# Fourier phase: PSUM working banks become one five-bank ring, and the output-side transposes become pairs of 64-row transposes

A Trainium2 kernel in Tile, reviewed for correctness before it was run.

## The reference

~~~python
import math
import jax, jax.numpy as jnp
from jax import lax
import numpy as np
D_MODEL = 1024
BATCH = 1
SEQ = 2048
DEPTH = 2
DEC_BATCH = 1
DEC_SEQ = 512
PAST_LEN = 128
HEAD_DIM = 64
N_HEADS = D_MODEL // HEAD_DIM
N_KV_HEADS = N_HEADS // 4
GROUP = N_HEADS // N_KV_HEADS
ATTN_WIDTH = N_HEADS * HEAD_DIM
KV_WIDTH = N_KV_HEADS * HEAD_DIM
ATTN_IN_WIDTH = 2 * ATTN_WIDTH + 2 * KV_WIDTH
WINDOW = 128
BLOCK = 128
NUM_BUCKETS = 32
MAX_DISTANCE = 128
N_FGROUPS = 4
FGROUP_CH = D_MODEL // N_FGROUPS
FOURIER_WIDTH = D_MODEL
RMS_EPS = 1e-6
N_MIXERS = 2
N_ATTN_LAYERS = (DEPTH + 1) // 2
N_FOURIER_LAYERS = DEPTH // 2
kernel_name = "hybrid_window_gqa_fnet_encoder"
def rmsnorm(x, g):
    xf = x.astype(jnp.float32)
    inv = lax.rsqrt(jnp.mean(xf * xf, axis=-1, keepdims=True) + RMS_EPS)
    return (xf * inv * g.astype(jnp.float32)).astype(x.dtype)
def t5_bucket_np(rel):
    half = NUM_BUCKETS // 2
    n = -rel
    ret = (n < 0).astype(np.int32) * half
    n = np.abs(n)
    max_exact = half // 2
    is_small = n < max_exact
    large = max_exact + (np.log(np.maximum(n, 1) / max_exact) / math.log(MAX_DISTANCE / max_exact)
                         * (half - max_exact)).astype(np.int32)
    large = np.minimum(large, half - 1)
    return (ret + np.where(is_small, n, large)).astype(np.int32)
def band_windows(t, nb):
    b = t.shape[0]
    tp = jnp.pad(t, ((0, 0), (BLOCK, BLOCK), (0, 0), (0, 0)))
    tb = tp.reshape(b, nb + 2, BLOCK, t.shape[2], t.shape[3])
    return jnp.concatenate([tb[:, :-2], tb[:, 1:-1], tb[:, 2:]], axis=2)
def banded_gqa_with_sink(q, k, v, rel_bias, sink):
    b, s = q.shape[0], q.shape[1]
    nb = s // BLOCK
    qb = q.reshape(b, nb, BLOCK, N_KV_HEADS, GROUP, HEAD_DIM)
    kw = band_windows(k, nb)
    vw = band_windows(v, nb)
    qi = np.arange(BLOCK)[:, None]
    kj = np.arange(3 * BLOCK)[None, :]
    rel = kj - BLOCK - qi
    band = np.abs(rel) <= WINDOW
    kpos = (np.arange(nb)[:, None] - 1) * BLOCK + np.arange(3 * BLOCK)[None, :]
    valid = (kpos >= 0) & (kpos < s)
    mask = jnp.asarray(band[None, :, :] & valid[:, None, :])
    bucket = jnp.asarray(t5_bucket_np(rel))
    bias = rel_bias.astype(jnp.float32)[bucket]
    bias = jnp.transpose(bias, (2, 0, 1)).reshape(N_KV_HEADS, GROUP, BLOCK, 3 * BLOCK)
    scale = HEAD_DIM ** -0.5
    scores = jnp.einsum('bnqhgd,bnkhd->bnhgqk', qb, kw).astype(jnp.float32) * scale + bias
    scores = jnp.where(mask[None, :, None, None, :, :], scores, -jnp.inf)
    sk = sink.astype(jnp.float32).reshape(N_KV_HEADS, GROUP)[None, None, :, :, None, None]
    m = jnp.maximum(jnp.max(scores, axis=-1, keepdims=True), sk)
    p = jnp.exp(scores - m)
    denom = jnp.sum(p, axis=-1, keepdims=True) + jnp.exp(sk - m)
    p = p / denom
    o = jnp.einsum('bnhgqk,bnkhd->bnqhgd', p, vw.astype(jnp.float32))
    return o.reshape(b, s, ATTN_WIDTH).astype(q.dtype)
def attention_layer(x, g, w_in, w_out, sink, rel_bias):
    b, s, _ = x.shape
    h = rmsnorm(x, g)
    z = h @ w_in
    q = z[..., :ATTN_WIDTH].reshape(b, s, N_HEADS, HEAD_DIM)
    k = z[..., ATTN_WIDTH:ATTN_WIDTH + KV_WIDTH].reshape(b, s, N_KV_HEADS, HEAD_DIM)
    v = z[..., ATTN_WIDTH + KV_WIDTH:ATTN_WIDTH + 2 * KV_WIDTH].reshape(b, s, N_KV_HEADS, HEAD_DIM)
    gate = z[..., ATTN_WIDTH + 2 * KV_WIDTH:]
    o = banded_gqa_with_sink(q, k, v, rel_bias, sink)
    return x + (o * jax.nn.silu(gate)) @ w_out
def fourier_layer(x, g, w_gate, w_out):
    b, s, d = x.shape
    h = rmsnorm(x, g)
    hg = h.astype(jnp.float32).reshape(b, s, N_FGROUPS, FGROUP_CH)
    f = jnp.fft.fftn(hg, axes=(1, 3), norm="ortho").real
    f = f.reshape(b, s, d).astype(x.dtype)
    gate = h @ w_gate
    return x + (f * jax.nn.silu(gate)) @ w_out
def trunk(x, rel_bias, attn_norm, attn_w_in, attn_w_out, attn_sink,
          fourier_norm, fourier_w_gate, fourier_w_out, final_norm):
    for i in range(DEPTH):
        j = i // N_MIXERS
        if i % N_MIXERS == 0:
            x = attention_layer(x, attn_norm[j], attn_w_in[j], attn_w_out[j], attn_sink[j], rel_bias)
        else:
            x = fourier_layer(x, fourier_norm[j], fourier_w_gate[j], fourier_w_out[j])
    return rmsnorm(x, final_norm)
def setup_inputs(seed: int = 0) -> dict:
    key = jax.random.key(seed)
    ks = jax.random.split(key, 12)
    f32 = jnp.float32
    return {
        "x_prompt": jax.random.normal(ks[0], (BATCH, SEQ, D_MODEL), f32),
        "x_sample": jax.random.normal(ks[1], (DEC_BATCH, DEC_SEQ, D_MODEL), f32),
        "rel_bias": 0.5 * jax.random.normal(ks[2], (NUM_BUCKETS, N_HEADS), f32),
        "attn_norm": 1.0 + 0.02 * jax.random.normal(ks[3], (N_ATTN_LAYERS, D_MODEL), f32),
        "attn_w_in": jax.random.normal(ks[4], (N_ATTN_LAYERS, D_MODEL, ATTN_IN_WIDTH), f32) * D_MODEL ** -0.5,
        "attn_w_out": jax.random.normal(ks[5], (N_ATTN_LAYERS, ATTN_WIDTH, D_MODEL), f32) * ATTN_WIDTH ** -0.5,
        "attn_sink": 0.5 * jax.random.normal(ks[6], (N_ATTN_LAYERS, N_HEADS), f32),
        "fourier_norm": 1.0 + 0.02 * jax.random.normal(ks[7], (N_FOURIER_LAYERS, D_MODEL), f32),
        "fourier_w_gate": jax.random.normal(ks[8], (N_FOURIER_LAYERS, D_MODEL, FOURIER_WIDTH), f32) * D_MODEL ** -0.5,
        "fourier_w_out": jax.random.normal(ks[9], (N_FOURIER_LAYERS, FOURIER_WIDTH, D_MODEL), f32) * FOURIER_WIDTH ** -0.5,
        "final_norm": 1.0 + 0.02 * jax.random.normal(ks[10], (D_MODEL,), f32),
    }
def reference(x_prompt, x_sample, rel_bias, attn_norm, attn_w_in, attn_w_out, attn_sink,
              fourier_norm, fourier_w_gate, fourier_w_out, final_norm):
    y_prompt = trunk(x_prompt, rel_bias, attn_norm, attn_w_in, attn_w_out, attn_sink,
                     fourier_norm, fourier_w_gate, fourier_w_out, final_norm)
    y_sample = trunk(x_sample, rel_bias, attn_norm, attn_w_in, attn_w_out, attn_sink,
                     fourier_norm, fourier_w_gate, fourier_w_out, final_norm)
    return (y_prompt, y_sample)
_drawn_inputs = setup_inputs
def setup_inputs(seed=0):
    import zlib
    import numpy as np
    out = dict(_drawn_inputs(seed))
    spreads = {}
    factors = {'attn_norm': 8.0, 'attn_sink': 8.0, 'fourier_norm': 36.032, 'final_norm': 8.532}
    for name, (base, spread) in spreads.items():
        noise = np.random.default_rng([zlib.crc32(name.encode()), seed]).standard_normal(out[name].shape)
        drawn = base * np.exp(spread * noise) if base else spread * noise
        out[name] = __import__('jax').numpy.asarray(drawn.astype(out[name].dtype))
    for name, factor in factors.items():
        out[name] = (out[name] * factor).astype(out[name].dtype)
    return out
~~~

## The kernel before

This version passed the check below.

Parts that the change does not touch are left out, as marked.

~~~python
import math
from collections import namedtuple
from contextlib import ExitStack
import concourse.bass as bass
from concourse import mybir
from concourse.masks import make_identity
from concourse._compat import with_exitstack
F32 = mybir.dt.float32
F32R = mybir.dt.float32r
BF16 = mybir.dt.bfloat16
I32 = mybir.dt.int32
AF = mybir.ActivationFunctionType
ALU = mybir.AluOpType
PSUM = bass.MemoryType.PSUM
ISSUE = mybir.DependencyInfo(mybir.DependencyClass.NoSync, mybir.DependencyReason.DATA)
DRAM = bass.MemoryType.DRAM
P = 128
D = 1024
SEQ = 2048
DEC = 512
T = SEQ + DEC
KD = D // P
NH = 16
HD = 64
EPS = 1e-6
WARM = 10
BIG = 2.0 ** 100
LINE = 512
LATE = (8, 9)
AGAIN = (0, 10, 11, 12)
CH = 512
CHUNKS = [(2048, SEQ, T), (0, 0, SEQ), (512, 0, SEQ), (1024, 0, SEQ), (1536, 0, SEQ)]
# ... lines 33 to 37 left out
):
    nc = tc.nc
    PE, ACT, DVE, POOL, SP = nc.tensor, nc.scalar, nc.vector, nc.gpsimd, nc.sync
    cpool = ctx.enter_context(tc.tile_pool(name="cpool", bufs=1))
    main = ctx.enter_context(tc.tile_pool(name="main", bufs=1))
    xp = ctx.enter_context(tc.tile_pool(name="xp", bufs=1))
    wstack = ctx.enter_context(ExitStack())
    wp = wstack.enter_context(tc.tile_pool(name="wp", bufs=1, side="right"))
    dram = ctx.enter_context(tc.tile_pool(name="dram", bufs=1, space=DRAM))
    pstack = ctx.enter_context(ExitStack())
    banks = [pstack.enter_context(tc.tile_pool(name="psum", bufs=4, space=PSUM))]
    ident = cpool.tile([P, P], F32, name="ident")
    make_identity(nc, ident)
    mhalf = cpool.tile([P, 8], F32, name="mhalf")
    POOL.memset(mhalf, -0.5)
    g0s = cpool.tile([P, KD], F32, name="g0s")
    x1d = dram.tile([T, D], F32, name="x1d")
    s2d = [dram.tile([n, D], F32, name=f"s2d{i}") for i, n in enumerate((SEQ, DEC))]
    odd = dram.tile([3, 2, P, D], F32, name="odd")
    gsd = dram.tile([4, P, D], F32, name="gsd")
    wsd = [dram.tile([P, 2, D], F32R, name=f"wsd{i}") for i in range(28)]
    evd = dram.tile([3, 2, P, D], F32, name="evd")
    sumd = [[dram.tile([P, 2, 512], F32, name=f"sumd{r}_{k}") for k in range(4)] for r in range(2)]
    b21d = [dram.tile([P, 2, 512], F32R, name=f"b21d{k}") for k in range(4)]
    fbd = [dram.tile([P, 2, 512], F32R, name=f"fbd{k}") for k in range(KD)]
    ftd = {w: [dram.tile([P, 2, 512], F32R, name=f"f{w}d{k}") for k in range(4)] for w in ("T1", "T2", "T3", "N4")}
    god = {k1: [dram.tile([P, D], F32, name=f"god{k1}_{i}") for i in range(2)] for k1 in (7, 3, 5)}
    def bank(name):
        return banks[-1].tile([P, 512], F32, tag="bank", name=name)
    def xtile(shape, dtype, name):
        return xp.tile(shape, dtype, align_bytes=LINE, tag="x", bufs=4, name=name)
    def htile(shape, dtype, name):
        return main.tile(shape, dtype, align_bytes=LINE, tag="hT", bufs=8, name=name)
    def inv_rms(ss, n, name, place=lambda ins: None):
        inv = main.tile([P, 8], F32, tag="inv", bufs=2, name=name)
        place(DVE.tensor_scalar(inv[:, :n], ss[:, :n], 1.0 / D, EPS, ALU.mult, ALU.add))
        POOL.tensor_tensor(inv[:, :n], inv[:, :n], mhalf[:, :n], ALU.pow)
        return inv
    def matmul3(out, a, b, start, stop, more=False):
        for i, j in ((0, 0), (0, 1), (1, 0)):
            pe(PE.matmul(out, a[i], b[j], start=start and i + j == 0, stop=stop and i == 1, skip_group_check=more))
    def fetch_w(n, name, late=None):
        w32 = stage[late is not None or n > 19 or n in (6, 7, 18, 19)](f"w32{name}")
        load = SP.dma_start(w32, w_in[n] if n < 20 else w_out[(n - 20) // 4, (n - 20) % 4])
        if late:
# ... lines 83 to 85 left out
    def load_w(c, n, name, lo_engine=None, late=None, w32=None):
        w = wp.tile([P, 2, D], F32R, align_bytes=LINE, tag="w", bufs=4, name=f"w{name}")
        if c == 1 and n in AGAIN:
            w32 = xtile([P, D], F32, f"w32{name}")
            SP.dma_start(w32, w_in[n])
            ACT.copy(w[:, 0], w32)
            DVE.tensor_tensor(w[:, 1], w32, f32(w[:, 0]), ALU.subtract)
            POOL.dma_start(f32(wsd[n]), f32(w))
            return w[:, 0], w[:, 1]
        if c:
            SP.dma_start(f32(w), f32(wsd[n]))
            return w[:, 0], w[:, 1]
        if w32 is None:
            w32 = fetch_w(n, name, late)
        ACT.copy(w[:, 0], w32)
        if lo_engine is None:
            for i in range(4):
                cs = slice(i * 256, i * 256 + 256)
                POOL.tensor_tensor(w[:, 1, cs], w32[:, cs], f32(w[:, 0, cs]), ALU.subtract)
        else:
# ... lines 106 to 110 left out
    def after(ins, anchor):
        if anchor is not None:
            tc.add_manual_dep(ins.ins, anchor.ins.name, ISSUE, reason="issue order")
    def seq(engine, ins):
        after(ins, chain.get(engine))
        chain[engine] = ins
# ... lines 117 to 119 left out
    def attention_phase():
        with ExitStack() as es:
            ap = es.enter_context(tc.tile_pool(name="attn", bufs=1))
            spsum = es.enter_context(tc.tile_pool(name="spsum", bufs=1, space=PSUM))
            stage.append(lambda name: wp.tile([P, D], F32, align_bytes=LINE, tag="uT", bufs=8, name=name))
            stage.append(lambda name: xtile([P, D], F32, name))
            def stats(c):
                tok, lo_t, hi_t = CHUNKS[c]
                nt = min(640, hi_t - tok) // P
                ss = main.tile([P, 8], F32, tag="ss", bufs=2, name=f"ss{c}")
# ... lines 130 to 144 left out
            def spread(c, inv, place=None):
                tok, lo_t, hi_t = CHUNKS[c]
                nt = min(640, hi_t - tok) // P
                if c:
                    invb = ap.tile([P, 640], F32, tag="invb", name=f"invb{c}")
                else:
                    invb = main.tile([P, 512], F32, tag="xr", bufs=3, name=f"invb{c}")
# ... lines 152 to 159 left out
            def make_h(c, invb, between={}):
# ... lines 161 to 163 left out
                for k in range(KD):
                    if invb is None:
                        if k % 2 == 0:
                            xk2 = wp.tile([P, 2, CH], F32, align_bytes=LINE, tag="uT", bufs=8, name=f"xk{c}_{k}")
# ... lines 168 to 174 left out
                    h = main.tile([P, 2, CH], F32R, align_bytes=LINE, tag="hT", bufs=8, name=f"h{c}_{k}")
# ... lines 176 to 184 left out
                    if n > CH:
                        if k % 4 == 0:
                            hl = ap.tile([P, 4, 2, P], F32R, align_bytes=LINE, tag="qab", bufs=2, name=f"hl{c}_{k}")
# ... lines 188 to 195 left out
            g0r = ap.tile([KD, P], F32, tag="tmp", bufs=2, name="g0r")
# ... lines 197 to 208 left out
            wk = wp.tile([P, 2, D], F32R, align_bytes=LINE, tag="w", bufs=4, name="wk0_0")
# ... lines 210 to 212 left out
            def piece(i):
                t, c0, c1 = parts[i]
                if wk2[t] is None:
                    wk2[1] = (
                        wp.tile([P, 2, D], F32R, align_bytes=LINE, tag="w", bufs=4, name="wk0_1"),
# ... lines 218 to 231 left out
            def bias_rows():
                rowd = dram.tile([NH, 512], F32, name="rowd")
                rb = ap.tile([33, NH], F32, tag="tmp", bufs=2, name="rb")
                DVE.memset(rb[32:33], 1.0)
                after(SP.dma_start(rb[:32], rel_bias), last_x[0])
                rbs = cpool.tile([33, 2, NH], F32R, name="rbs")
                oh = ap.tile([33, 512], F32, tag="s", bufs=2, name="oh")
                after(SP.dma_start(oh, onehot), last_x[0])
                ohr = ap.tile([33, 512], F32R, tag="tmp", bufs=2, name="ohr")
# ... lines 241 to 246 left out
                brow = ap.tile([NH, 512], F32, tag="tmp", bufs=2, name="brow")
                DVE.tensor_copy(brow, bp[:NH])
                POOL.dma_start(rowd, brow)
                sk = ap.tile([P, NH], F32, tag="sk", name="sk")
# ... lines 251 to 254 left out
            for i in range(4):
                spt.append(spsum.tile([P, 512], F32, name=f"spt{i}"))
# ... lines 257 to 259 left out
            kall = ap.tile([P, 4, 2, 768], F32R, align_bytes=LINE, name="kwin")
# ... lines 261 to 267 left out
            def kv_proj(c, hs, halo, norms=None, early=None):
# ... lines 269 to 285 left out
                wk = early or [load_w(c, 8 + t, f"k{c}_{t}", DVE) for t in range(2)]
                def wslice(w, k, c0, n):
                    hi, lo = w[k // 4]
                    ks = slice((k % 4) * 256 + c0, (k % 4) * 256 + c0 + n)
                    return hi[:, ks], lo[:, ks]
                def cols(h, c0, n):
                    return h[0][:, c0 : c0 + n], h[1][:, c0 : c0 + n]
                kps = [spt[1 + t][:, :n] for t in range(2)]
# ... lines 294 to 296 left out
                if halo:
# ... lines 298 to 300 left out
                    kh = ap.tile([P, 256], F32, tag="tmp", bufs=2, name=f"kh{c}")
# ... lines 302 to 318 left out
                for i0 in range(0, len(blocks), 4):
# ... lines 320 to 328 left out
                    for i, (src, c0, b) in enumerate(group):
                        v = ap.tile([P, 4, 2, HD], F32R, align_bytes=LINE, tag="v", bufs=6, name=f"v{c}_{b}")
                        vp = ps[i].rearrange("p (g d) -> p g d", g=4)
                        sc = 0.5
                        if inv is not None:
                            sc = ap.tile([P, 1], F32, tag="vsc", bufs=2, name=f"vsc{c}_{b}")
# ... lines 335 to 349 left out
            def qg_proj(c, p, hs, res, invb=None):
# ... lines 351 to 364 left out
                def evac_q():
                    ps = scaled(st["psq"], invb, f"q{p}")
                    qab = ap.tile([P, 2, CH], F32R, align_bytes=LINE, tag="qab", bufs=2, name=f"qab{c}_{p}")
# ... lines 368 to 371 left out
                def evac_g():
                    ps = scaled(st["psg"], invb, f"g{p}")
                    th = ap.tile([P, CH], F32, tag="tmp", bufs=2, name=f"th{c}_{p}")
                    seq(ACT, ACT.activation(th, ps, AF.Tanh, scale=0.5))
                    s = ap.tile([P, CH], F32, tag="s", bufs=2, name=f"s{c}_{p}")
# ... lines 377 to 388 left out
            def attention(c, p, res, uTs):
# ... lines 390 to 392 left out
                def start(behind=None):
                    bt = ap.tile([P, 2, 386], F32, tag="bias", bufs=2, name=f"b{c}_{p}")
# ... lines 395 to 400 left out
                    uT = wp.tile([P, 2, CH], F32R, align_bytes=LINE, tag="uT", bufs=8, name=f"uT{c}_{p}")
# ... lines 402 to 411 left out
                def span(b):
# ... lines 413 to 415 left out
                    return gb, k0, k1
                def scores(b, banks):
                    gb, k0, k1 = span(b)
                    for i, (qp, kp) in enumerate(((0, 0), (0, 1), (1, 0))):
# ... lines 420 to 433 left out
                def biased(b, j):
                    e0, e1 = edges(b)
                    ps = st.pop(("ps", b, j))
                    s = st[b, j] = ap.tile([P, 388], F32, tag="S", bufs=5, name=f"S{c}_{p}_{b}_{j}")
# ... lines 438 to 458 left out
                def transp(b, second):
                    gb, k0, k1 = span(b)
                    ss = [st.pop((b, j)) for j in range(2)]
                    if not second:
                        st["pts"] = ap.tile([P, 2, 2, 3, 2, P], F32R, align_bytes=LINE, tag="pt", bufs=1, name=f"pts{c}_{p}_{b}")
# ... lines 464 to 467 left out
                    for j in range(2):
                        for kb in range(k0, k1):
                            for h in range(2):
# ... lines 471 to 473 left out
                                ))
                def parts(b):
                    gb, k0, k1 = span(b)
                    for h, ps in enumerate(st.pop(("pt", b))):
# ... lines 478 to 498 left out
                def out_evac(b):
                    ps = st.pop("av").rearrange("p (b h q) -> p b h q", b=2, h=2)
                    t2 = ap.tile([64, 2, 2, P], F32, tag="t2", bufs=1, name=f"t2{c}_{p}_{b}")
# ... lines 502 to 506 left out
                    else:
                        o, eng = ap.tile([P, 2, P], F32, tag="o", bufs=2, name=f"o{c}_{p}_{b}"), POOL
# ... lines 509 to 524 left out
            def out_proj(c, uTs):
                tok = CHUNKS[c][0]
                steps = []
                st = {}
                def mm(half, k, tiles):
                    if k == 0 and 3 in tiles:
                        own = [bank(f"op{c}_{half}_{i}") for i in range(3 if half else 1)]
# ... lines 532 to 542 left out
                def residual(half, i, place=None):
                    if place is None:
                        place = main.tile([P, 512], F32, tag="xr", bufs=3, name=f"xr{c}_{half}_{i}")
# ... lines 546 to 550 left out
                def places():
                    t = ap.tile([P, 6, 512], F32, align_bytes=LINE, tag="pt", bufs=1, name=f"xrl{c}")
# ... lines 553 to 603 left out
            def out_sums(k):
                rows = []
                def load():
                    for r in (k, k + 4):
# ... lines 608 to 610 left out
                        rows.append(t)
                def sums(two):
                    (b11, b12), (b21, b22) = ((t[:, 0], t[:, 1]) for t in rows)
                    if two:
# ... lines 615 to 634 left out
            AT = (1, 4, 6, 9, 13, 17, 18, 20, 23, 26, 27, 32, 33)
            EXTRA = {c: dict(zip(AT, gate_sums(c - 1) + out_sums(c - 1))) for c in range(1, 5)}
            for steps in EXTRA.values():
                steps.update({i: store for i in (7, 12, 22, 30, 37)})
            def quarters(place, k):
                t = ready["B", k] = place([P, 2, 512], F32, f"w32B_{k}")
                for half, r in enumerate((2 * k, 2 * k + 1)):
                    after(SP.dma_start(t[:, half], w_gate[half, r // 2, :, (r % 2) * 512 : (r % 2) * 512 + 512]), last_exp[0])
            def ahead():
                def transform():
                    t = ready["table"] = ap.tile([P, 640], F32, tag="invb", name="chan32")[:, :512]
# ... lines 646 to 670 left out
            AHEAD = ahead()
# ... lines 672 to 677 left out
            for c in range(len(CHUNKS)):
# ... lines 679 to 729 left out
                for n in range(17):
# ... lines 731 to 797 left out
                    for i in range(half):
                        (work or op).pop(0)()
                chain.pop(PE)
                if c == len(CHUNKS) - 1:
                    for i in range(2):
# ... lines 803 to 806 left out
    def fourier_phase(tail):
        with ExitStack() as es:
            fp = es.enter_context(tc.tile_pool(name="four", bufs=1, reuse_waits="tile"))
            psum2 = es.enter_context(tc.tile_pool(name="psum2", bufs=3, space=PSUM, side="right", reuse_waits="tile"))
            gb = fp.tile([P, D], F32, tag="gb", bufs=1, name="g1b")
            mir = fp.tile([P, 8], I32, name="mir")
            def left(shape, dtype, name):
                return fp.tile(shape, dtype, align_bytes=LINE, tag="L", bufs=20, name=name)
            def right(shape, dtype, name):
                return zp.tile(shape, dtype, align_bytes=LINE, tag="R", bufs=16, name=name)
            ch = ready["chan"]
            def zt(name):
                return right([P, D], F32, name)
            def split(t, src, lo_engine=DVE):
                ACT.copy(t[:, 0], src)
                for cs in (slice(0, 256), slice(256, 512)) if lo_engine is POOL else (slice(0, 512),):
                    lo_engine.tensor_tensor(t[:, 1, cs], src[:, cs], f32(t[:, 0, cs]), ALU.subtract)
                return t[:, 0], t[:, 1]
            def split_T(src, name, flip=False):
                out = []
                for hf in range(2):
                    ps = bank(f"tr{name}_{hf}")
                    for k in range(4):
                        c0 = (hf * 4 + k) * P
                        PE.transpose(ps[:, k * P : (k + 1) * P], src[:, c0 : c0 + P], ident)
                    t = main.tile([P, 2, 512], F32R, align_bytes=LINE, tag="hT", bufs=8, name=f"tT{name}_{hf}")
                    src4 = ps.rearrange("p (k q) -> p k q", k=4)
                    if flip:
                        src4 = src4[:, :, ::-1]
                    hi, lo = (t[:, i].rearrange("p (k q) -> p k q", k=4) for i in range(2))
                    ACT.copy(hi, src4)
                    DVE.tensor_tensor(lo, src4, f32(hi), ALU.subtract)
                    for k in range(4):
                        out.append((t[:, 0, k * P : (k + 1) * P], t[:, 1, k * P : (k + 1) * P]))
                return out
            def sumsq(src, name, place=lambda ins: None):
                ss = main.tile([P, 8], F32, tag="ss", bufs=2, name=f"ss{name}")
                junk = fp.tile([P, 512], F32, tag="c12", bufs=1, name=f"jk{name}").bitcast(BF16)
                ACT.activation(junk, src, AF.Square, accum_out=ss[:, 0:1])
                return inv_rms(ss, 1, f"inv{name}", place)
            class Pair:
# ... lines 848 to 854 left out
                def norms(self, i):
                    xt = self.x[i]
                    inv = sumsq(xt, f"b{self.ts[i]}")
                    after(DVE.scalar_tensor_tensor(xt, xt, inv[:, 0:1], gb, ALU.mult, ALU.mult), last_z[0])
                def turn(self, i, hf):
                    name = f"b{self.ts[i]}_{hf}"
                    ps = bank(f"tr{name}")
                    for k in range(4):
                        c0 = (k * 2 + hf) * P
                        PE.transpose(ps[:, k * P : (k + 1) * P], self.x[i][:, c0 : c0 + P], ident)
                    self.ps[i, hf] = ps
                    if (i, hf) != (1, 0):
                        self.A[i, hf] = self.own(ps, name)
                def own(self, src, name):
                    t = htile([P, 2, 512], F32R, f"tT{name}")
                    ACT.copy(t[:, 0], src)
                    DVE.tensor_tensor(t[:, 1], src, f32(t[:, 0]), ALU.subtract)
                    return t[:, 0], t[:, 1]
                def odd(self):
# ... lines 874 to 876 left out
                def sums(self, i):
                    ps, F = self.ps, self.F
                    if i in (1, 4):
                        self.pair = xtile([P, 2, 512], F32, f"s{i}_{self.n}")
                    out = F[i] = self.pair[:, i in (2, 3)]
                    if i % 2:
# ... lines 883 to 889 left out
                    DVE.tensor_tensor(out, a, b, op)
                def parts(self, i):
                    self.S[i] = split(left([P, 2, 512], F32R, f"S{i}_{self.n}"), self.F[i])
                def z(self, hf):
# ... lines 894 to 926 left out
            last_z, last_c = [None], [None]
            def prod(out, a, b, ks, first):
                for k in ks:
                    cs = slice(k * P, (k + 1) * P)
# ... lines 931 to 938 left out
            def gates(pr, hooks):
                n, A, S = pr.n, pr.A, pr.S
                W = psum2.tile([P, 512], F32, tag="acc", name=f"W{n}")
                Z = psum2.tile([P, 512], F32, tag="acc", name=f"Z{n}")
                X = psum2.tile([P, 512], F32, tag="acc", name=f"X{n}")
# ... lines 944 to 946 left out
                def silu(c, i, half):
                    th = main.tile([P, 512], F32, tag="xr", bufs=3, name=f"gt{pr.ts[i]}_{half}")
# ... lines 949 to 970 left out
                c12 = fp.tile([P, 512], F32, tag="c12", bufs=1, name=f"c12_{n}")
# ... lines 972 to 1016 left out
            order = [[16, 17, 18, 19]] + [[a, a + 4, a + 8, a + 12] for a in range(4)]
            pairs = [Pair(2 * gi + i // 2, tiles[i : i + 2]) for gi, tiles in enumerate(order) for i in (0, 2)]
            pairs[0].x = [ready["x", i] for i in range(2)]
            def second(i):
# ... lines 1021 to 1023 left out
            split_steps = [("T", k) for k in range(4)] + [("B", k) for k in (3, 0, 1, 2)]
            for i, s in enumerate(tail):
                s()
                if i in (3, 5):
# ... lines 1028 to 1031 left out
                    pairs[1].norms((8, 10).index(i) ^ 1)
                if 1 <= i < 9:
                    w, k = split_steps[i - 1]
                    take(ready[w, k], k, left, *{"T": ("T2", "T1"), "B": ("B11", "B22")}[w])
            wstack.close()
            pstack.close()
            banks.append(es.enter_context(tc.tile_pool(name="psum3", bufs=5, space=PSUM, reuse_waits="tile")))
            zp = es.enter_context(tc.tile_pool(name="zp", bufs=1, side="right", reuse_waits="tile"))
            def turns1(pr):
                pr.turn(1, 0)
                pr.turn(1, 1)
                pr.sums(1)
                pr.odd()
            def turns2(pr):
                pr.turn(0, 0)
                pr.sums(2)
                pr.parts(1)
                pr.turn(0, 1)
                pr.sums(4)
                pr.parts(2)
            def turns3(pr):
                pr.parts(4)
            def turns4(pr):
                pr.sums(3)
                pr.parts(3)
            def combine(pr):
                if pr.n % 2 == 0:
# ... lines 1059 to 1061 left out
                if gi == 4:
                    kept.extend(r)
                    return
                for i in range(4):
# ... lines 1066 to 1068 left out
            for hf in range(2):
                pr.turn(0, hf)
            for hf in range(2):
                pr.z(hf)
            turns1(pr)
            for i in (2, 4):
                pr.sums(i)
            pr.parts(1)
            pr.parts(2)
            turns3(pr)
# ... lines 1079 to 1095 left out
            gfb = fp.tile([P, D], F32, tag="gb", bufs=1, name="gfb")
# ... lines 1097 to 1103 left out
            def gated(name, r, place):
# ... lines 1105 to 1111 left out
                return s2
            def position_loads(name, tab, tiles):
                return [gated(name, r, xtile) for r in tiles], table(name, tab, left)
            def halves_of(name, gr, gs, hf):
                out = []
                for i, g in enumerate((gr, gs)):
                    if g is not None:
                        t = main.tile([P, 2, 512], F32R, align_bytes=LINE, tag="hT", bufs=8, name=f"g{name}_{hf}_{i}")
# ... lines 1120 to 1124 left out
            last_b = [None]
            def position(name, tab, gr, gs, tiles, loads=None, parts=None, between=None, later=None):
                s2s, tb = loads or position_loads(name, tab, tiles)
                cs, sn, ns = [(tb[:, 2 * i], tb[:, 2 * i + 1]) for i in range(3)]
                bp = bank(f"B{name}")
                us = [zt(f"u{name}_{i}") for i in range(len(tiles))]
                for hf in range(2):
                    if hf and between:
                        between()
                    ts = parts[hf] if parts and parts[hf] else halves_of(name, gr, gs, hf)
                    def acc(out, tabs, c0, n):
                        for i, (w, t) in enumerate(zip(tabs, ts)):
                            v = [
# ... lines 1138 to 1148 left out
                    for v in uv[1:]:
                        ACT.copy(v[:, :, 0 : P + 1 : P], a[:, :, 0 : P + 1 : P])
                        DVE.tensor_tensor(v[:, :, 1:P], re, im, ALU.add)
                        DVE.tensor_tensor(v[:, :, P + 1 : 256], re, im, ALU.subtract)
                    DVE.tensor_tensor(uv[0][:, :, P + 1 : 256], re, im, ALU.add)
                    last_b[0] = DVE.tensor_tensor(re, re, im, ALU.subtract)
                for u, s2 in zip(us, s2s):
                    if later is None:
                        DVE.tensor_tensor(u, u, s2, ALU.mult)
                    else:
                        later.append(lambda u=u, s2=s2: after(DVE.tensor_tensor(u, u, s2, ALU.mult), last_c[0]))
                return list(zip(us, tiles))
            def out_rows(r):
                dst, off = (y_prompt, 0) if r[0] < SEQ else (y_sample, SEQ)
# ... lines 1163 to 1171 left out
            def finish(uT, r):
                r0 = r[0]
                x2 = residual(r)
                for half in range(2):
                    ps = psum2.tile([P, 512], F32, tag="acc", name=f"fo{r0}_{half}")
                    for k in range(KD):
                        matmul3(ps, uT[k], wo[half * KD + k], k == 0, k == KD - 1)
                    xs = x2[:, half * 512 : half * 512 + 512]
                    DVE.tensor_tensor(xs, xs, ps, ALU.add)
                normed(x2, r)
            class Outs:
                def __init__(self, k1, us):
                    self.n, self.us, self.ps, self.A, self.F, self.S, self.x2 = k1, us, {}, {}, {}, {}, None
                def load(self):
                    self.x2 = [residual(r) for u, r in self.us]
                def turn(self, i, hf):
                    u, r = self.us[i]
                    ps = bank(f"tr{self.n}_{i}{hf}")
                    for k in range(4):
                        c0 = (hf * 4 + k) * P
                        PE.transpose(ps[:, k * P : (k + 1) * P], u[:, c0 : c0 + P], ident)
                    v = ps.rearrange("p (k q) -> p k q", k=4)
                    self.ps[i, hf] = v[:, :, ::-1] if r[2] is not None else v
                def own(self, i, hf):
                    t = htile([P, 2, 512], F32R, f"tT{self.n}_{i}{hf}")
                    hi, lo = (t[:, j].rearrange("p (k q) -> p k q", k=4) for j in range(2))
                    ACT.copy(hi, self.ps[i, hf])
                    DVE.tensor_tensor(lo, self.ps[i, hf], f32(hi), ALU.subtract)
                    self.A[i, hf] = t[:, 0], t[:, 1]
                def sums(self, i):
                    ps, F = self.ps, self.F
                    if i in (1, 4):
                        self.pair = left([P, 2, 512], F32, f"F{i}_{self.n}")
                    out = F[i] = self.pair[:, i in (2, 3)].rearrange("p (k q) -> p k q", k=4)
                    if i % 2:
                        ACT.copy(out, ps[1, 0])
                    a, b, op = {
                        1: lambda: (out, ps[1, 1], ALU.add),
                        2: lambda: (F[1], ps[0, 0], ALU.subtract),
                        3: lambda: (ps[0, 0], out, ALU.subtract),
                        4: lambda: (ps[0, 1], F[2], ALU.subtract),
                    }[i]()
                    DVE.tensor_tensor(out, a, b, op)
                    t = (right if i < 3 else htile)([P, 2, 512], F32R, f"S{i}_{self.n}")
                    self.S[i] = split(t, self.pair[:, i in (2, 3)])
                def operands(self):
                    self.turn(0, 0)
                    self.own(0, 0)
                    self.turn(1, 0)
                    self.turn(1, 1)
                    self.sums(1)
                    self.sums(2)
                    self.turn(0, 1)
                    self.sums(4)
                    self.own(0, 1)
                    self.sums(3)
                    self.own(1, 1)
                def products(self, hooks, last=False):
                    A, S, four = self.A, self.S, range(4)
                    (xa, xb), q = self.x2, (slice(0, 512), slice(512, 1024))
                    W = psum2.tile([P, 512], F32, tag="acc", name=f"Wo{self.n}")
                    Z = psum2.tile([P, 512], F32, tag="acc", name=f"Zo{self.n}")
# ... lines 1234 to 1240 left out
                    def third():
                        prod(W, S[2], ft["T2"], four, False)
                        add(xa, 1, W)
                    hooks[1](third)
                    prod(Z, S[4], wo[12:16], four, False)
                    add(xa, 1, Z)
                    X = psum2.tile([P, 512], F32, tag="acc", name=f"Xo{self.n}")
                    prod(X, A[0, 1], wo[4:8], four, True)
                    add(xa, 0, X)
                    hooks[2]()
                    if not last:
                        normed(xa, self.us[0][1])
                    else:
                        ya, yb = zt("ya"), zt("yb")
                        turned = DVE.tensor_tensor(ya, xa, gfb, ALU.mult)
                        inv = sumsq(xa, "fa", lambda ins: after(ins, turned))
                        scaled = ACT.activation(ya, ya, AF.Copy, scale=inv[:, 0:1])
                        SP.dma_start(out_rows(self.us[0][1]), ya)
                    prod(W, S[3], ft["T3"], four, False)
                    add(xb, 1, W)
                    if not last:
                        prod(W, A[1, 1], ft["N4"], four, False)
                        add(xb, 0, W)
                        normed(xb, self.us[1][1])
                        return
                    ss = main.tile([P, 8], F32, tag="ss", bufs=2, name="ssl")
                    junk = fp.tile([P, 512], F32, tag="c12", bufs=1, name="jkl").bitcast(BF16)
# ... lines 1268 to 1276 left out
                    for half in range(2):
                        cs = slice(half * 256, half * 256 + 256)
                        V = bank(f"Vo{half}")[:, :256]
                        prod(V, A[1, 1], [(w[0][:, cs], w[1][:, cs]) for w in ft["N4"]], four, True)
                        prev = DVE.tensor_tensor(xb[:, cs], xb[:, cs], V, ALU.add)
                        square(cs, 1 + half)
                        if not half:
                            prev = weigh(q[1], prev)
                            sums = DVE.tensor_scalar(ss[:, 0:1], ss[:, 0:1], 1.0 / D, EPS, ALU.mult, ALU.add)
# ... lines 1286 to 1289 left out
                    after(mean, prev)
                    weigh(slice(0, 256), mean)
                    inv = main.tile([P, 8], F32, tag="inv", bufs=2, name="invl")
                    DVE.scalar_tensor_tensor(inv[:, 0:1], ss[:, 2:3], 1.0 / D, ss[:, 1:2], ALU.mult, ALU.add)
                    POOL.tensor_tensor(inv[:, 0:1], inv[:, 0:1], mhalf[:, 0:1], ALU.pow)
                    out = out_rows(self.us[1][1])
                    for i, on_act in ((0, False), (3, True), (2, False), (1, False)):
                        cs = slice(i * 256, i * 256 + 256)
                        if on_act:
                            ACT.activation(yb[:, cs], yb[:, cs], AF.Copy, scale=inv[:, 0:1])
# ... lines 1300 to 1305 left out
            def f_sums(w, place):
                for k in range(4):
                    t = place([P, 2, 512], F32R, f"f{w}_{k}")
                    SP.dma_start(f32(t), f32(ftd[w][k]))
                    ft[w].append((t[:, 0], t[:, 1]))
            def pair(k1, R, base):
                if k1 == 0 or 2 * k1 == R:
                    return [(base + k1, R, None)]
                return [(base + k1, R, None), (base + R - k1, R, k1 if R == 16 else 0)]
            pend = []
            def step(*positions):
                new = [t for p in positions for t in position(*p)]
                if pend:
                    finish(*pend.pop(0))
                new = [(split_T(u, f"u{r[0]}", r[2] is not None), r) for u, r in new]
                for f in pend:
                    finish(*f)
                pend[:] = new
            def sample(k1, ids, g_place, s2_places, tb_place):
                name, tiles = f"s{k1}", pair(k1, 4, SEQ)
                gl = []
                for i, place in zip(ids, g_place):
                    g = place([P, D], F32, f"gl{i}")
                    SP.dma_start(g, gsd[i])
                    gl.append(g)
                tb = table(name, 4 * k1, tb_place)
                s2s = [gated(name, r, place) for r, place in zip(tiles, s2_places)]
                return name, 4 * k1, gl[0], gl[1] if len(gl) > 1 else None, tiles, (s2s, tb)
            POOL.dma_start(mir, mirror)
            first, early, wo, w32f, products = [], [], [], [], []
            def f_load(k):
                if k < 4:
# ... lines 1338 to 1345 left out
            def f_split(k):
                for kk in range(2):
                    t = left([P, 2, 512], F32R, f"wo{2 * k + kk}")
                    src = w32f[k][:, kk]
                    tc.keep_in_program_order(ACT.copy(t[:, 0], src))
                    DVE.tensor_tensor(t[:, 1], src, f32(t[:, 0]), ALU.subtract)
                    wo.append((t[:, 0], t[:, 1]))
            def turn_first(i):
                u, r = first[i]
                pend.append((split_T(u, f"u{r[0]}", r[2] is not None), r))
            one = sample(1, (2, 3), (xtile, xtile), (xtile, left), htile)
            gates(pairs[-1], {
                0: [lambda: f_load(0)],
                1: [lambda: f_load(1), lambda: early.append(sample(0, (0,), (left,), (xtile,), left))],
                2: [lambda: f_load(2), lambda: early.append(sample(2, (1,), (left,), (xtile,), left))],
                3: [lambda: first.extend(position(*one, later=products)), lambda: f_load(3)],
                4: [lambda: [f() for f in products], lambda: f_load(4)],
                5: [lambda: turn_first(0), lambda: f_load(5)],
                6: [lambda: turn_first(1)],
            })
            new = position(*early[0])
            f_split(4)
            new += position(*early[1])
            f_split(5)
            for k in (6, 7):
                f_load(k)
            for k in (6, 7):
                f_split(k)
            finish(*pend.pop(0))
            new = [(split_T(u, f"u{r[0]}", r[2] is not None), r) for u, r in new]
            finish(*pend.pop(0))
            pend += new
            G = {}
            w0, w2 = [], []
            for i, l in enumerate((w0, w2)):
                for a in range(3):
                    t = zt(f"ev{a}_{i}")
# ... lines 1383 to 1385 left out
            A, S = ALU.add, ALU.subtract
# ... lines 1387 to 1391 left out
            def emit(*ks):
                step(*((f"p{k1}", k1, *G[k1], pair(k1, 16, 0)) for k1 in ks))
            e, g4r = pm(w0[0], w0[2], "e0")
            f, g4s = pm(w0[1], w0[3], "f0")
# ... lines 1396 to 1409 left out
            for a in range(4):
                for i, l in enumerate((pc, qs)):
                    if a == 3:
                        l.append(kept[2 + i])
# ... lines 1414 to 1457 left out
            for k1, k2 in ((1, 7), (7, 3), (3, 5), (5, None)):
# ... lines 1459 to 1465 left out
                def transform(third):
                    if not ft["N4"]:
                        f_sums("N4", left)
                    nxt["o"] = Outs(k1, position(name, k1, *gl, tiles, (nxt["s"], tb), nxt["p"], third))
                def turns():
                    nxt["o"].operands()
                    nxt["o"].load()
# ... lines 1473 to 1484 left out
def constants():
# ... lines 1486 to 1490 left out
    onehot[32, ~inside] = BIG
    def parts(a):
        m, e = np.frexp(a)
        hi = np.ldexp(np.round(m * 4096.0) / 4096.0, e)
# ... lines 1495 to 1530 left out
_OUTS = [((SEQ, D), 'float32'), ((DEC, D), 'float32')]
def kernel(**inputs):
# ... lines 1533 to 1539 left out
    for name, a in layout(**{k: _np.asarray(v) for k, v in inputs.items()}).items():
        a = _np.ascontiguousarray(a)
        arrays[f"in_{name}_dram"] = a
        args.append(nc.dram_tensor(f"in_{name}_dram", a.shape, _mybir.dt.from_np(a.dtype), kind="ExternalInput").ap())
    for i, (shape, dtype) in enumerate(_OUTS):
        dt = _mybir.dt.from_np(_np.dtype(dtype))
        args.append(nc.dram_tensor(f"out_{i}_dram", shape, dt, kind="ExternalOutput").ap())
# ... lines 1547 to 1552 left out
~~~

## The change

The five working banks of the Fourier phase become one PSUM tile, `ring`, that `bank()` hands out in rotation through `slot()`. The transposes ahead of the output projection are split into two 64-row halves, which sit in different row groups of the PE array and write different banks, so that neighbouring transposes can overlap. `half_turns` issues them alternately under a `seq("turns", ...)` chain. The evacuations then read both banks through one strided view and put the halves back in token order, with both axes reversed for mirrored tiles.

~~~diff
--- before.py
+++ after.py
@@ -62,9 +62,30 @@
     fbd = [dram.tile([P, 2, 512], F32R, name=f"fbd{k}") for k in range(KD)]
     ftd = {w: [dram.tile([P, 2, 512], F32R, name=f"f{w}d{k}") for k in range(4)] for w in ("T1", "T2", "T3", "N4")}
     god = {k1: [dram.tile([P, D], F32, name=f"god{k1}_{i}") for i in range(2)] for k1 in (7, 3, 5)}
     def bank(name):
+        if ring:
+            return ring[0][:, slot()]
         return banks[-1].tile([P, 512], F32, tag="bank", name=name)
+    ring, used = [], [0]
+    def slot():
+        used[0] += 1
+        return (used[0] - 1) % 5
+    def half_turns(tiles):
+        views = []
+        for src in tiles:
+            a, b = sorted((slot(), slot()))
+            two = ring[0][:, a : b + 1 : b - a]
+            views.append(two.rearrange("p h (k q) -> p k h q", k=KD))
+            for k in range(KD):
+                for h in range(2):
+                    hp = slice(64 * h, 64 * h + 64)
+                    seq("turns", PE.transpose(
+                        two[:, h, 64 * k : 64 * k + 64], src[hp, k * P : (k + 1) * P], ident[hp, hp]
+                    ))
+        return views
+    def quarters(t):
+        return t.rearrange("p (k h q) -> p k h q", k=4, h=2)
     def xtile(shape, dtype, name):
         return xp.tile(shape, dtype, align_bytes=LINE, tag="x", bufs=4, name=name)
     def htile(shape, dtype, name):
         return main.tile(shape, dtype, align_bytes=LINE, tag="hT", bufs=8, name=name)
@@ -821,25 +842,22 @@
                 ACT.copy(t[:, 0], src)
                 for cs in (slice(0, 256), slice(256, 512)) if lo_engine is POOL else (slice(0, 512),):
                     lo_engine.tensor_tensor(t[:, 1, cs], src[:, cs], f32(t[:, 0, cs]), ALU.subtract)
                 return t[:, 0], t[:, 1]
-            def split_T(src, name, flip=False):
-                out = []
+            def turned(us):
+                out = [[] for u in us]
+                views = half_turns([u for u, r in us])
                 for hf in range(2):
-                    ps = bank(f"tr{name}_{hf}")
-                    for k in range(4):
-                        c0 = (hf * 4 + k) * P
-                        PE.transpose(ps[:, k * P : (k + 1) * P], src[:, c0 : c0 + P], ident)
-                    t = main.tile([P, 2, 512], F32R, align_bytes=LINE, tag="hT", bufs=8, name=f"tT{name}_{hf}")
-                    src4 = ps.rearrange("p (k q) -> p k q", k=4)
-                    if flip:
-                        src4 = src4[:, :, ::-1]
-                    hi, lo = (t[:, i].rearrange("p (k q) -> p k q", k=4) for i in range(2))
-                    ACT.copy(hi, src4)
-                    DVE.tensor_tensor(lo, src4, f32(hi), ALU.subtract)
-                    for k in range(4):
-                        out.append((t[:, 0, k * P : (k + 1) * P], t[:, 1, k * P : (k + 1) * P]))
-                return out
+                    for (u, r), v, parts in zip(us, views, out):
+                        t = main.tile([P, 2, 512], F32R, align_bytes=LINE, tag="hT", bufs=8, name=f"tTu{r[0]}_{hf}")
+                        src = v[:, 4 * hf : 4 * hf + 4]
+                        if r[2] is not None:
+                            src = src[:, :, ::-1, ::-1]
+                        hi, lo = (quarters(t[:, i]) for i in range(2))
+                        ACT.copy(hi, src)
+                        DVE.tensor_tensor(lo, src, f32(hi), ALU.subtract)
+                        parts += [(t[:, 0, k * P : (k + 1) * P], t[:, 1, k * P : (k + 1) * P]) for k in range(4)]
+                return [(parts, r) for parts, (u, r) in zip(out, us)]
             def sumsq(src, name, place=lambda ins: None):
                 ss = main.tile([P, 8], F32, tag="ss", bufs=2, name=f"ss{name}")
                 junk = fp.tile([P, 512], F32, tag="c12", bufs=1, name=f"jk{name}").bitcast(BF16)
                 ACT.activation(junk, src, AF.Square, accum_out=ss[:, 0:1])
@@ -1034,9 +1052,10 @@
                     w, k = split_steps[i - 1]
                     take(ready[w, k], k, left, *{"T": ("T2", "T1"), "B": ("B11", "B22")}[w])
             wstack.close()
             pstack.close()
-            banks.append(es.enter_context(tc.tile_pool(name="psum3", bufs=5, space=PSUM, reuse_waits="tile")))
+            psum3 = es.enter_context(tc.tile_pool(name="psum3", bufs=1, space=PSUM, reuse_waits="tile"))
+            ring.append(psum3.tile([P, 5, 512], F32, name="ring"))
             zp = es.enter_context(tc.tile_pool(name="zp", bufs=1, side="right", reuse_waits="tile"))
             def turns1(pr):
                 pr.turn(1, 0)
                 pr.turn(1, 1)
@@ -1183,27 +1202,24 @@
                 def __init__(self, k1, us):
                     self.n, self.us, self.ps, self.A, self.F, self.S, self.x2 = k1, us, {}, {}, {}, {}, None
                 def load(self):
                     self.x2 = [residual(r) for u, r in self.us]
-                def turn(self, i, hf):
-                    u, r = self.us[i]
-                    ps = bank(f"tr{self.n}_{i}{hf}")
-                    for k in range(4):
-                        c0 = (hf * 4 + k) * P
-                        PE.transpose(ps[:, k * P : (k + 1) * P], u[:, c0 : c0 + P], ident)
-                    v = ps.rearrange("p (k q) -> p k q", k=4)
-                    self.ps[i, hf] = v[:, :, ::-1] if r[2] is not None else v
+                def turns(self):
+                    for i, v in enumerate(half_turns([u for u, r in self.us])):
+                        for hf in range(2):
+                            src = v[:, 4 * hf : 4 * hf + 4]
+                            self.ps[i, hf] = src[:, :, ::-1, ::-1] if self.us[i][1][2] is not None else src
                 def own(self, i, hf):
                     t = htile([P, 2, 512], F32R, f"tT{self.n}_{i}{hf}")
-                    hi, lo = (t[:, j].rearrange("p (k q) -> p k q", k=4) for j in range(2))
+                    hi, lo = (quarters(t[:, j]) for j in range(2))
                     ACT.copy(hi, self.ps[i, hf])
                     DVE.tensor_tensor(lo, self.ps[i, hf], f32(hi), ALU.subtract)
                     self.A[i, hf] = t[:, 0], t[:, 1]
                 def sums(self, i):
                     ps, F = self.ps, self.F
                     if i in (1, 4):
                         self.pair = left([P, 2, 512], F32, f"F{i}_{self.n}")
-                    out = F[i] = self.pair[:, i in (2, 3)].rearrange("p (k q) -> p k q", k=4)
+                    out = F[i] = quarters(self.pair[:, i in (2, 3)])
                     if i % 2:
                         ACT.copy(out, ps[1, 0])
                     a, b, op = {
                         1: lambda: (out, ps[1, 1], ALU.add),
@@ -1214,15 +1230,12 @@
                     DVE.tensor_tensor(out, a, b, op)
                     t = (right if i < 3 else htile)([P, 2, 512], F32R, f"S{i}_{self.n}")
                     self.S[i] = split(t, self.pair[:, i in (2, 3)])
                 def operands(self):
-                    self.turn(0, 0)
+                    self.turns()
                     self.own(0, 0)
-                    self.turn(1, 0)
-                    self.turn(1, 1)
                     self.sums(1)
                     self.sums(2)
-                    self.turn(0, 1)
                     self.sums(4)
                     self.own(0, 1)
                     self.sums(3)
                     self.own(1, 1)
@@ -1316,9 +1329,9 @@
             def step(*positions):
                 new = [t for p in positions for t in position(*p)]
                 if pend:
                     finish(*pend.pop(0))
-                new = [(split_T(u, f"u{r[0]}", r[2] is not None), r) for u, r in new]
+                new = turned(new)
                 for f in pend:
                     finish(*f)
                 pend[:] = new
             def sample(k1, ids, g_place, s2_places, tb_place):
@@ -1350,10 +1363,9 @@
                     tc.keep_in_program_order(ACT.copy(t[:, 0], src))
                     DVE.tensor_tensor(t[:, 1], src, f32(t[:, 0]), ALU.subtract)
                     wo.append((t[:, 0], t[:, 1]))
             def turn_first(i):
-                u, r = first[i]
-                pend.append((split_T(u, f"u{r[0]}", r[2] is not None), r))
+                pend.extend(turned(first[i : i + 1]))
             one = sample(1, (2, 3), (xtile, xtile), (xtile, left), htile)
             gates(pairs[-1], {
                 0: [lambda: f_load(0)],
                 1: [lambda: f_load(1), lambda: early.append(sample(0, (0,), (left,), (xtile,), left))],
@@ -1371,9 +1383,9 @@
                 f_load(k)
             for k in (6, 7):
                 f_split(k)
             finish(*pend.pop(0))
-            new = [(split_T(u, f"u{r[0]}", r[2] is not None), r) for u, r in new]
+            new = turned(new)
             finish(*pend.pop(0))
             pend += new
             G = {}
             w0, w2 = [], []
~~~

## The check

The check is the build for the chip, then a run in the instruction-level simulator with its race detector on. The run must end, and the outputs must be finite and agree with the reference within bounds. The ways it can end:

A. it passes
B. a data race: two accesses to the same memory (SBUF, PSUM or DRAM) that nothing orders, a PSUM bank conflict among them
C. a semaphore race: a wait that different increments can meet, or an increment or clear that is not ordered with a wait and can change what the wait sees
D. deadlock or hang: instructions wait on each other for ever, whether the build finds the cycle, the simulator stops, or the run times out
E. NaN or inf turns up in an output or on the way
F. wrong values: finite, but they differ from the reference by more than the check allows
G. a read of memory that was never written or still holds another tile's data, or an access out of bounds
H. the build refuses the kernel: no space, an operand or instruction that the hardware rules do not allow, or a check of the builder such as low-precision accumulation
I. the chip stops the program with an error

## The review, before the run

**Lifetime of ring slots (highest risk).** The old `bank()` made a new pool tile. Its slot stayed taken until the last accessor, so a long-lived bank could sit while short-lived ones came and went around it. The new `return ring[0][:, slot()]` is strict rotation, `(used[0] - 1) % 5`. Nothing marks a slot as still needed. All five slots belong to one tile, so Tile orders a rewrite only after reads that the code has already emitted. A read emitted after the rewrite becomes a read of the new data. The rule is therefore that no bank may be read after five further `slot()` calls.

Checked against that rule:
- `Outs.operands`: `half_turns` takes four slots, and every read follows with no other `bank()`. Safe.
- `turned`: two slots per tile. `early[0]` and `early[1]` give one tile each by `pair(0, 4, ..)` and `pair(2, 4, ..)`, and `turn_first` passes one tile. `step` is safe up to two tiles; three would need six slots. The `emit` calls are not shown.
- `position`: `bp` lives over both halves. With about one further bank per half that is roughly three slots. Safe.
- `Vo0`, `Vo1`: short. Safe.
- `Pair`: not safe by inspection. `turn` keeps `self.ps[i, hf] = ps`, and `sums` reads it later.

The first pair, with numbers:
- `pr.turn(0, hf)` takes slots 0 and 1.
- `pr.z(hf)` runs twice. Its body is left out, but it appears to be the channel transform, which needs PSUM. The visible `psum2.tile` calls are the gate, `finish` and `Outs` accumulators, so `z` most likely calls `bank()`. One bank per call is slots 2 and 3.
- `turns1` then does `turn(1, 0)` in slot 4 and `turn(1, 1)` in slot 0.
- Only then does `for i in (2, 4): pr.sums(i)` run. By the matching table in `Outs`, sum 2 subtracts `ps[0, 0]`. That view is slot 0, which the transpose of the second tile has overwritten.

`sums(3)` in `turns4` reads `ps[0, 0]` and `ps[1, 0]` later still. The old pool coped, because each `z` bank was freed while the turn banks stayed held. If this reading is right, `F[2]`, `F[4]` and the gate are finite and wrong. No race arises, since the overwrite is correctly ordered after the reads already emitted.

**Order and engine conflicts.** The h=0 and h=1 transposes go to different banks (`two[:, h, ...]`), as concurrent row tiles require. `slot()` gives distinct neighbours. The wrapped pair (4, 0) sorts to `0:5:4`, still two banks. Both `hf` halves of one source now share both banks, so ACT and DVE touch the same bank more often. The Trainium skill's PSUM page makes even read against read a collision. Here every access is in one tile, where Tile serialises same-bank pairs of two engines. The strided and reversed footprint must be computed properly for that, which is a small risk.

**Deadlock.** The `"turns"` chain runs forward in program order. hT tiles are allocated in a new order but in the same number, four per two sources out of eight. Safe.

**Layout.** `v[p, k, h, q]` is `src[64h+q, 128k+p]`. `quarters` writes token 64h+q. Reversing h and q gives 127 minus the token, as the old flip did. `ident[hp, hp]` is a true 64×64 identity at matching partitions. Correct.

**Build.** Each operand has three free dimensions. Each DVE add takes one PSUM input. `psum3` takes five banks beside the three of `psum2`. Reading several banks in one instruction is allowed by the skill's advanced engine details page. The `quarters` inside `attention_phase` is local to it, and `turned` inside `products` is a local variable. No clash.

**Unwritten reads.** Each view is fully written by its 16 transposes. Safe.

Least trusted: `bank()` returning a rotating slot while `Pair.ps` outlives the calls to `z`.

A 0.15, B 0.05, C 0.01, D 0.03, E 0.01, F 0.67, G 0.02, H 0.05, I 0.01

Forecast: F

## The result

The version gave wrong values.

~~~text
output 0 (1, 2048, 1024): relative error 1.005e-05 (under 2e-2 is asked for); farthest at (0, 1905, 394): -6.205655097961426 for -6.204702854156494
output 1 (1, 512, 1024): relative error 5.995e-01 (under 2e-2 is asked for); farthest at (0, 235, 351): 26.691917419433594 for -12.661012649536133
~~~

## Why

The error falls on one side only. Output 0 has relative error 1.005e-05 and output 1 has 5.995e-01. The machinery that serves the prompt therefore works there: the 64-row transposes, `quarters`, the double reversal, `Outs` and `turned`, and `position` with its banks from the ring. The fault most likely lies where the sample takes its own path.

One such path is visible. `order = [[16, 17, 18, 19]] + ...` makes `pairs[0]` the first two sample tiles, and `pairs[0].x` is filled ahead of the rest. The straight-line block that starts `pr.turn(0, hf)`, `pr.z(hf)`, `turns1(pr)` evidently serves that first pair. The name `pr` is set in lines left out. The other pairs appear to go through `turns1` to `turns4`.

The cause is `return ring[0][:, slot()]` with `(used[0] - 1) % 5`. Before the change each `bank()` was its own tile, and its slot stayed taken until its last read. After it, the fifth `slot()` call following a hand-out gives the same bank again, whether or not a read is still to come. All the views belong to one tile. Tile orders the new write after the reads already emitted, and a read emitted later is an ordinary read of the new data. No race or stale-tile message can follow, only wrong finite numbers.

In the block, count the calls after `turn(0, 0)`:
- `turn(0, 1)` is one.
- The two `z` calls take 2n, where n is the number of banks per `z`. The body of `z` is left out.
- `turns1` takes `turn(1, 0)` and `turn(1, 1)`, which is two.

The total is 3 + 2n, so n = 1 is enough for the fifth call, `turn(1, 1)`, to overwrite `ps[0, 0]`. Only then does `pr.sums(2)` run. If `Pair` uses the table printed in `Outs`, sum 2 should be A21 + A22 − A11. With n = 1 it becomes A21 + A22 − (A21 − A22) = 2·A22, since `pr.odd()` in `turns1` has rewritten that bank in between. Sum 4 is built from it and is wrong too.

Sum 3 reads `ps[0, 0]` and `ps[1, 0]`. In the block it is not among the sums shown, so it comes later still. It is exposed to any hand-outs in between, and two of them would be enough to overwrite `ps[0, 0]` even if `z` took no bank. The matrix `A[0, 0]` was copied at once by `own`, so the products on it are unharmed.

These sums feed the gate of tiles 16 and 17. The worst row, 235, lies in sample rows 128 to 255. That is tile 17 if tiles are consecutive groups of 128 tokens. This fits, but it is one point.

No repair is shown. The smallest one the evidence supports is to move the `pr.z(hf)` loop in this block below every sum that reads `pr.ps`. Sum 3 with `pr.parts(3)` belongs directly after sum 4, before any further `bank()`. Four live banks then fit a ring of five. An alternative is to give `Pair.turn` real pool tiles, but the three banks of `psum2` and the five of the ring fill all eight, so those banks would have to come out of the ring. Both are aimed at the cause traced here, and neither has been run.

The evidence does not settle how many banks `z` takes, where sum 3 of the first pair is emitted, or which of the sums was wrong. A fault in another sample-only line left out is not excluded.

## On a chip

Yes. By the account above, the overwrite and the later read are ordered by the waits that Tile emits, so a chip would compute the same wrong sample output. Nothing shown suggests that it would report an error, and no chip run is shown.

## The review in hindsight

The forecast was right, and the deciding step was the rule "no bank may be read after five further `slot()` calls", applied to the first pair with slot numbers. It reached `ps[0, 0]` in slot 0 being overwritten by `turn(1, 1)` before `sums(2)`. It also explained why no race would be reported.

The review stopped short of naming the output. It traced "the first pair" without noting that `order` starts with `[16, 17, 18, 19]`, so only `y_sample` would suffer. That line is printed and would have sharpened the forecast.

"`Pair`: not safe by inspection" was right as a warning, and the result narrows it. The correct prompt output shows that the prompt pairs, from `pairs[2]` on, kept within the ring; it says nothing of `pairs[1]`, which holds sample tiles 18 and 19. What appears to fail is this block's order, with `z` between the turns and the sums. The one bank per `z` was marked as an assumption, and it remains one.

## What to carry to other kernels

When pool tiles are replaced by a hand-rotated ring inside one tile, the pool's lifetime tracking is lost, and an early reuse becomes a well-ordered read of the wrong data, except where transposes or matmuls of two PE row tiles write one bank with no other engine's access between them, since Tile adds no wait there. For every hand-out, count the later hand-outs up to its last read, along every path. Pay most attention to prologues that run the same helpers in another order than the steady loop. When one output is right and another wrong, look first at the code that only the wrong one passes through.
